# A change to a kernel

A Trainium2 kernel in Tile for eight cores. Each change is traced through the code before it is run; then its result is given, and at the end why.

## The inputs

From the reference program:

~~~python
D_MODEL = 2048
BATCH = 1
SEQ = 256
DEPTH = 1
A_HEADS = 16
A_HEAD_DIM = 128
A_PATTERNS = ((128, 1), (512, 4), (2048, 16))
A_BLOCK = 128
A_WIDTH = A_HEADS * A_HEAD_DIM
B_HEADS = 16
Q_LORA = 512
KV_LORA = 512
QK_NOPE = 128
QK_ROPE = 64
V_HEAD = 128
ROPE_THETA = 10000.0
Q_BLOCK = 128
N_KEYS = 128
N_EXPERTS = N_KEYS * N_KEYS
PEER_HEADS = 8
PEER_QDIM = 256
PEER_TOPK = 16
PEER_CHUNK = 128
LN_EPS = 1e-5
RMS_EPS = 1e-6
ALPHA = (2.0 * DEPTH) ** 0.25
BETA = (8.0 * DEPTH) ** -0.25
NEG = -1e30
IN_SIZES = (A_WIDTH, A_WIDTH, A_WIDTH, Q_LORA, KV_LORA, QK_ROPE, 2 * D_MODEL)
IN_WIDTH = sum(IN_SIZES)
IN_SPLITS = tuple(int(v) for v in np.cumsum(IN_SIZES)[:-1])
kernel_name = 'hybrid_dilated_mla_peer_deepnorm'
~~~

The reference program's inputs, by name, type and shape, before any split over the cores:

~~~text
x: bfloat16 [1, 256, 2048]
w_in: bfloat16 [1, 2048, 11328]
b_gates: bfloat16 [1, 4096]
a_w_out: bfloat16 [1, 2048, 2048]
mla_q_norm: bfloat16 [1, 512]
mla_w_uq: bfloat16 [1, 512, 3072]
mla_kv_norm: bfloat16 [1, 512]
mla_w_ukv: bfloat16 [1, 512, 4096]
mla_w_out: bfloat16 [1, 2048, 2048]
w_out: bfloat16 [1, 2048, 2048]
ln1_g: bfloat16 [1, 2048]
ln1_b: bfloat16 [1, 2048]
peer_w_query: bfloat16 [1, 2048, 2048]
peer_sub_keys_1: bfloat16 [1, 128, 128]
peer_sub_keys_2: bfloat16 [1, 128, 128]
peer_expert_down: bfloat16 [1, 16384, 2048]
peer_expert_up: bfloat16 [1, 16384, 2048]
ln2_g: bfloat16 [1, 2048]
ln2_b: bfloat16 [1, 2048]
~~~

## The kernel

This version passes the check below.

~~~python
import math
import ml_dtypes
import numpy as np
import concourse.bass as bass
import concourse.tile as tile
from concourse import mybir
F32 = mybir.dt.float32
BF = mybir.dt.bfloat16
F16 = mybir.dt.float16
U16 = mybir.dt.uint16
ALU = mybir.AluOpType
AF = mybir.ActivationFunctionType
AX = mybir.AxisListType
GROUPS = [list(range(8))]
ALPHA = 2.0 ** 0.25
KB = 1024
_CORES = ("core_a", "core_b", "hbm")
def input_shard_spec():
    return {
        "a_w_out": (None, None, _CORES),
        "mla_w_uq": (None, None, _CORES),
        "mla_w_ukv": (None, None, _CORES),
        "mla_w_out": (None, None, _CORES),
        "w_out": (None, _CORES, None),
        "peer_w_query": (None, None, _CORES),
        "peer_expert_down": (None, _CORES, None),
        "peer_expert_up": (None, _CORES, None),
    }
def _alibi_tables():
    out = np.zeros((8, 128, 2, 2, 384), dtype=ml_dtypes.bfloat16)
    i = np.arange(256)[:, None]
    j = np.arange(256)[None, :]
    d = i - j
    cnt = ((d >= 0) & (d <= 128)).astype(np.float64)
    cnt += (d >= 0) & (d % 4 == 0)
    cnt += (d >= 0) & (d % 16 == 0)
    for head in range(16):
        slope = 2.0 ** (-8.0 * (head + 1) / 16)
        val = np.where(cnt > 0, -slope * d + np.log(np.maximum(cnt, 0.5)), -1e30)
        hi = val.astype(ml_dtypes.bfloat16)
        lo = np.where(cnt > 0, val - hi.astype(np.float64), 0.0).astype(ml_dtypes.bfloat16)
        for part, m in enumerate((hi, lo)):
            out[head // 2, :, part, head % 2, 0:128] = m[0:128, 0:128]
            out[head // 2, :, part, head % 2, 128:384] = m[128:256, :]
    return out.reshape(8, 128, 1536)
def _rope_table():
    half = 32
    inv = (np.float32(10000.0) ** (-np.arange(half, dtype=np.float32) / half)).astype(np.float32)
    ang = np.arange(256, dtype=np.float32)[:, None] * inv[None, :]
    c = np.cos(ang).T.astype(np.float32)
    s = np.sin(ang).T.astype(np.float32)
    swap = np.zeros((64, 64), np.float32)
    for m in range(64):
        swap[(m + 32) % 64, m] = 1.0
    return np.concatenate(
        [np.concatenate([c, c], 0), np.concatenate([-s, s], 0), swap], 1
    )
def kernel(tc: tile.TileContext, ins: dict, outs: list) -> None:
    nc = tc.nc
    v, sc, te, gp, sy = nc.vector, nc.scalar, nc.tensor, nc.gpsimd, nc.sync
    pid = sy.partition_id()
    pidv = v.partition_id()
    with (
        tc.sbuf_pool(name="arena", bufs=1) as ar,
        tc.sbuf_pool(name="small", bufs=1) as sm,
        tc.sbuf_pool(name="work", bufs=2) as wk,
        tc.psum_pool(name="pmm", bufs=4) as pmm,
        tc.psum_pool(name="plg", bufs=2) as plg,
        tc.psum_pool(name="ptp", bufs=2) as ptp,
    ):
        def at(off, shape, dt, name):
            return ar.tile(shape, dt, name=name, offset=int(off))
        bump = {"p": 36 * KB}
        slots = {}
        def early(shape, dt, name):
            size = int(np.prod(shape[1:])) * mybir.dt.size(dt)
            size = -(-size // 32) * 32
            t = at(bump["p"], shape, dt, name)
            bump["p"] += size
            assert bump["p"] <= 64 * KB, name
            return t
        def early2(shape, dt, name):
            n, offs = slots.setdefault(name, [0, []])
            if n < 2:
                offs.append(bump["p"])
                t = early(shape, dt, f"{name}{n}")
            else:
                t = at(offs[n % 2], shape, dt, f"{name}{n}")
            slots[name][0] += 1
            return t
        def rsqrt(y, x, tmp):
            I32 = mybir.dt.int32
            v.tensor_scalar(tmp.bitcast(I32), x.bitcast(I32), 1, None, op0=ALU.logical_shift_right)
            v.tensor_scalar(y.bitcast(I32), tmp.bitcast(I32), -1.0, 1597463007.0, op0=ALU.mult, op1=ALU.add)
            for _ in range(3):
                v.scalar_tensor_tensor(tmp, y, -0.5, y, op0=ALU.mult, op1=ALU.mult)
                v.tensor_tensor(tmp, tmp, x, op=ALU.mult)
                v.scalar_tensor_tensor(y, tmp, 1.5, y, op0=ALU.add, op1=ALU.mult)
        def mm(name="mm"):
            return pmm.tile([128, 512], F32, name="mm")
        def lg():
            return plg.tile([128, 512], F32, name="lg")
        def xchg(out, in_, **word):
            with tc.collective(replica_groups=GROUPS, shared_outs=[out], sems=1) as cc:
                (s,) = cc.sems
                cc.remote_dma_broadcast_einops(out, in_, remote_sem=s, **word)
                cc.wait_inc(s, 16, acquire=[out])
        class Group:
            def __init__(self, outs):
                self.block = tc.collective(replica_groups=GROUPS, shared_outs=[t[:] for t in outs], sems=len(outs))
                self.cc = self.block.__enter__()
                self.sems = list(self.cc.sems)
            def send(self, out, in_, **word):
                s = self.sems.pop(0)
                self.cc.remote_dma_broadcast_einops(out, in_, remote_sem=s, **word)
                self.cc.wait_inc(s, 16, acquire=[out])
            def close(self):
                self.block.__exit__(None, None, None)
        def load_rows(t, src):
            src = src.rearrange("(k p) c -> p k c", p=128)
            return [lambda k=k: sy.dma_start(out=t[:, k : k + 2], in_=src[:, k : k + 2]) for k in range(0, 16, 2)]
        stack = tc.manual_schedule(
            engines={mybir.EngineType.PE, mybir.EngineType.DVE, mybir.EngineType.Activation, mybir.EngineType.SP}
        )
        stack.__enter__()
        identf = sm.tile([128, 128], F32, name="identf")
        gp.memset(identf[:], 0.0)
        gp.affine_select(
            out=identf[:], in_=identf[:], compare_op=ALU.not_equal, fill=1.0, base=0,
            pattern=[[-1, 128]], channel_multiplier=1,
        )
        identb = sm.tile([128, 128], BF, name="identb")
        identh = sm.tile([128, 128], F16, name="identh")
        onesf = sm.tile([128, 128], F32, name="onesf")
        gp.memset(onesf[:], 1.0 / 2048)
        onesb = sm.tile([128, 2], BF, name="onesb")
        gp.memset(onesb[:], 1.0)
        cmask = sm.tile([128, 128], BF, name="cmask")
        gp.memset(cmask[:], 0.0)
        gp.affine_select(
            out=cmask[:], in_=cmask[:], compare_op=ALU.is_ge, fill=-1e30, base=0,
            pattern=[[-1, 128]], channel_multiplier=1,
        )
        iota16 = sm.tile([128, 16], F16, name="iota16")
        gp.iota(iota16[:], pattern=[[1, 16]], base=0, channel_multiplier=0, allow_small_or_imprecise_dtypes=True)
        xn = at(0, [128, 8, 512], BF, "xn")
        xs = ins["x"][0].rearrange("(c j) (a d) -> a j c d", j=32, a=4)
        for a in range(4):
            (sy if a % 2 == 0 else sc).dma_start(out=xn[32 * a : 32 * a + 32], in_=xs[a])
        w_in = ins["w_in"][0]
        def load_win(t, col, eng=sy):
            src = w_in[:, col].rearrange("(a b j q) c -> a q j b c", a=4, b=8, q=2)
            for a in range(4):
                for q in range(2):
                    eng.dma_start(out=t[32 * a : 32 * a + 32, :, q, :], in_=src[a, q])
        wc = at(96 * KB, [128, 8, 2, 128], BF, "wc")
        load_win(wc[:], bass.ds(pid * 128 + 6144, 128))
        wkr = at(100 * KB, [128, 8, 2, 64], BF, "wkr")
        wqk = [at((102 + 8 * m) * KB, [128, 8, 2, 256], BF, f"wqk{m}") for m in range(2)]
        wv = at(118 * KB, [128, 8, 2, 256], BF, "wv")
        wg = [at((126 + 8 * m) * KB, [128, 8, 2, 256], BF, f"wg{m}") for m in range(2)]
        vrow = sm.tile([4, 128], BF, name="vrow")
        nrow = sm.tile([8, 128], BF, name="nrow")
        gp.dma_start(out=nrow[0:4, :], in_=ins["mla_q_norm"][0].rearrange("(k p) -> k p", k=4))
        gp.dma_start(out=nrow[4:8, :], in_=ins["mla_kv_norm"][0].rearrange("(k p) -> k p", k=4))
        load_win(wkr[:], slice(7168, 7232), gp)
        load_win(wqk[0][:], bass.ds(pid * 256, 256))
        lrow = sm.tile([32, 256], BF, name="lrow")
        for n, nm in enumerate(("ln1_g", "ln1_b", "ln2_g", "ln2_b")):
            sy.dma_start(
                out=lrow[8 * n : 8 * n + 8, :].rearrange("b (a i) -> b a i", a=4),
                in_=ins[nm][0].rearrange("(a b i) -> b a i", a=4, b=8),
            )
        for hf in range(2):
            sy.dma_start(
                out=vrow[2 * hf : 2 + 2 * hf, :],
                in_=ins["b_gates"][0][bass.ds(pid * 256 + 2048 * hf, 256)].rearrange("(m p) -> m p", m=2),
            )
        load_win(wqk[1][:], bass.ds(pid * 256 + 2048, 256))
        load_win(wv[:], bass.ds(pid * 256 + 4096, 256))
        ed = ins["peer_expert_down"][0].rearrange("(e c j) (a d) -> e a j c d", c=4, j=32, a=4)
        EdT, nats = {}, {}
        def load_ed(et):
            nat = at((152, 156, 184, 188, 152, 156, 184, 188, 96, 118, 122, 152, 156, 184, 188, 96)[et] * KB, [128, 4, 512], BF, f"nat{et}")
            for a in range(4):
                sy.dma_start(out=nat[32 * a : 32 * a + 32], in_=ed[et, a])
            nats[et] = nat
        abias = at(149 * KB, [128, 1536], BF, "abias")
        ab_d = nc.inline_tensor(_alibi_tables(), name="c_alibi")
        sy.dma_start(out=abias[:], in_=ab_d[:][bass.ds(pid, 1)].rearrange("o p f -> (o p) f"))
        uq = at(142 * KB, [128, 4, 384], BF, "uq")
        sy.dma_start(out=uq[:], in_=ins["mla_w_uq"][0].rearrange("(k p) c -> p k c", p=128))
        rope_d = nc.inline_tensor(_rope_table(), name="c_rope")
        rope = early([64, 576], F32, "rope")
        sy.dma_start(out=rope[:], in_=rope_d[:])
        ropec, ropes, swp = rope[:, 0:256], rope[:, 256:512], rope[:, 512:576]
        krows = sm.tile([128, 2, 128], BF, name="krows")
        for m in range(2):
            sy.dma_start(out=krows[:, m, :], in_=ins[f"peer_sub_keys_{m + 1}"][0])
        load_ed(0)
        ukv = at(145 * KB, [128, 4, 512], BF, "ukv")
        sy.dma_start(out=ukv[:], in_=ins["mla_w_ukv"][0].rearrange("(k p) c -> p k c", p=128))
        load_win(wg[0][:], bass.ds(pid * 256 + 7232, 256))
        load_ed(1)
        load_win(wg[1][:], bass.ds(pid * 256 + 7232 + 2048, 256))
        awo = at(64 * KB, [128, 16, 256], BF, "awo")
        mwo = at(72 * KB, [128, 16, 256], BF, "mwo")
        wout = at(80 * KB, [128, 2, 2048], BF, "wout")
        wq = at(88 * KB, [128, 8, 2, 256], BF, "wq")
        wq_s = ins["peer_w_query"][0].rearrange("(a b j q) c -> a j b (q c)", a=4, b=8, q=2)
        first = load_rows(awo, ins["a_w_out"][0]) + load_rows(mwo, ins["mla_w_out"][0])
        after = {
            3: [
                lambda k=k, q=q: sy.dma_start(
                    out=wout[:, k, q : q + 512], in_=ins["w_out"][0][128 * k : 128 * k + 128, q : q + 512]
                )
                for q in range(0, 2048, 512)
                for k in range(2)
            ],
            5: [
                lambda a=a, b=b: sy.dma_start(
                    out=wq[32 * a : 32 * a + 32, b : b + 4].rearrange("p b q c -> p b (q c)"), in_=wq_s[a][:, b : b + 4]
                )
                for a in range(4)
                for b in range(0, 8, 4)
            ],
        }
        for f in first:
            f()
        load_ed(2)
        for f in after[3]:
            f()
        load_ed(3)
        chunks = {"n": 0, "limit": 9}
        def blocks(out, lo, src):
            v.transpose(
                out[:].rearrange("p b t q -> p b (t q)").bitcast(F32)[:, :, lo : lo + 32],
                src.bitcast(F32).rearrange("p (b j) -> p b j", j=32),
            )
        def tr_to(n):
            tr(max(0, n - chunks["n"]))
        def tr(n):
            for _ in range(n):
                et, c = divmod(chunks["n"], 4)
                if et >= chunks["limit"]:
                    return
                if c == 0:
                    EdT[et] = at(4 * et * KB, [128, 8, 128, 2], BF, f"EdT{et}")
                blocks(EdT[et], 32 * c, nats[et][:, c, :])
                chunks["n"] += 1
                if c == 3 and et < 4:
                    load_ed(et + 4)
                    for f in after.get(et + 4, ()):
                        f()
                    if et == 3:
                        for n in range(8, 11):
                            load_ed(n)
                elif c == 3 and et < 9:
                    load_ed(et + 7)
        xT = at(160 * KB, [128, 8, 256, 2], BF, "xT")
        for c in range(8):
            blocks(xT, 32 * c, xn[:, c, :])
        v.tensor_copy(identb[:], identf[:])
        vecs = sm.tile([128, 76], F32, name="vecs")
        pst = ptp.tile([128, 1024], BF, name="tp")
        te.transpose(pst[:, 0:8], nrow[:], identb[0:8, 0:8])
        v.tensor_copy(vecs[:, 68:76], pst[:, 0:8])
        gown = sm.tile([128, 1], F32, name="gown")
        v.tensor_copy(gown[:], vecs[:, bass.ds(pidv + 68, 1)])
        bgh = sm.tile([128, 4], F32, name="bgh")
        TILES = [(b, q) for b in range(8) for q in range(2)]
        def proj(out, w, lo, width):
            for n, (b, q) in enumerate(TILES):
                te.matmul(out, w[:, b, q, lo : lo + width], xT[:, b, :, q], start=n == 0, stop=n == 15)
        csend = early([128, 130], F32, "csend")
        ps = mm()
        proj(ps[:, 0:256], wc, 0, 128)
        sc.activation(csend[:, 0:128].bitcast(F16), ps[:, 0:256], AF.Identity, scale=gown[:, 0:1])
        sqc = early([128, 256], BF, "sqc")
        sc.activation(sqc[:], ps[:, 0:256], AF.Square)
        qT = early([128, 2, 256], F16, "qT")
        kT = early([128, 2, 256], F16, "kT")
        vA = early([128, 2, 256], F16, "vA")
        crecv = early([128, 8, 130], F32, "crecv")
        for hh in range(2):
            ps = mm()
            proj(ps[:, 0:256], wqk[0], 128 * hh, 128)
            sc.activation(qT[:, hh, :], ps[:, 0:256], AF.Copy, scale=128.0 ** -0.5)
            if hh == 1:
                ps = lg()
                for t in range(2):
                    te.matmul(
                        ps[:, t : t + 1], sqc[:, 128 * t : 128 * t + 128], onesb[:, 0:1], start=True, stop=True
                    )
                v.tensor_copy(csend[:, 128:130], ps[:, 0:2])
                xchg(crecv[:], csend[:], repeat="R p f -> S p R f")
                v.tensor_copy(identh[:], identf[:])
                sel16f = sm.tile([128, 16], F32, name="sel16f")
                v.tensor_reduce(
                    sel16f[:], identf[:].rearrange("p (r t) -> p t r", t=16), axis=AX.X, op=ALU.add
                )
                sel16 = sm.tile([128, 16], F16, name="sel16")
                v.tensor_copy(sel16[:], sel16f[:])
                tpv = ptp.tile([128, 1024], BF, name="tp")
                te.transpose(tpv[:, 64:68], vrow[:], identb[0:4, 0:4])
                for q in range(2):
                    te.transpose(tpv[:, 32 * q : 32 * q + 32], lrow[:, q::2], identb[0:32, 0:32])
                v.tensor_scalar(bgh[:], tpv[:, 64:68], 0.5, None, op0=ALU.mult)
                v.tensor_copy(
                    vecs[:, 0:64].rearrange("p (n b q) -> p q n b", n=4, q=2),
                    tpv[:, 0:64].rearrange("p (q n b) -> p q n b", q=2, n=4),
                )
                xown = sm.tile([128, 16, 32], F32, name="xown")
                for it in range(2):
                    for q in range(2):
                        v.tensor_scalar(
                            xown[:].rearrange("p (b q) (i t) -> p q i b t", q=2, i=2)[:, q, it],
                            xT[:, :, bass.ds(pidv * 16 + 128 * it, 16), q], ALPHA, None, op0=ALU.mult,
                        )
        for hh in range(2):
            ps = mm()
            proj(ps[:, 0:256], wqk[1], 128 * hh, 128)
            sc.copy(kT[:, hh, :], ps[:, 0:256])
        for t in range(2):
            ps = mm()
            for n, (b, q) in enumerate(TILES):
                te.matmul(
                    ps[:, 0:256], xT[:, b, 128 * t : 128 * t + 128, q], wv[:, b, q, :], start=n == 0, stop=n == 15
                )
            sc.copy(vA[:, t, :], ps[:, 0:256])
        crec = [crecv[:, r, 0:128].bitcast(F16) for r in range(8)]
        ab = abias[:].rearrange("p (s h c) -> p s h c", s=2, h=2)
        asend = [sm.tile([128, 2, 128], F16, name=f"asend{it}") for it in range(2)]
        bsend = [sm.tile([128, 2, 128], F16, name=f"bsend{it}") for it in range(2)]
        qn = early([128, 2, 256], F16, "qn")
        kn = early([128, 2, 256], F16, "kn")
        qr = early([64, 2, 256], F16, "qr")
        krr = early([64, 256], F16, "krr")
        vB = early([128, 2, 256], F16, "vB")
        rms = early([128, 2, 2], F32, "rms")
        rsc = early([128, 2], F32, "rsc")
        units = [(br, hh, it) for it in range(2) for br in "AB" for hh in range(2)]
        state = {}
        def step1(u):
            br, hh, it = units[u]
            L = 128 * (it + 1)
            tk = slice(128 * it, 128 * it + 128)
            ps = lg()
            m = wk.tile([128, 4], F32, name="sm_m")
            if br == "A":
                lo = 0 if it == 0 else 128
                te.matmul(ps[:, 0:L], qT[:, hh, tk], kT[:, hh, 0:L], start=True, stop=False)
                te.matmul(ps[:, 0:L], identb[:], ab[:, 0, hh, lo : lo + L], start=False, stop=False)
                te.matmul(ps[:, 0:L], identb[:], ab[:, 1, hh, lo : lo + L], start=False, stop=True)
                scale = 1.0
            else:
                te.matmul(ps[:, 0:L], qn[:, hh, tk], kn[:, hh, 0:L], start=True, stop=False)
                te.matmul(ps[:, 0:L], qr[:, hh, tk], krr[:, 0:L], start=False, stop=False)
                te.matmul(ps[:, L - 128 : L], identb[:], cmask[:], start=False, stop=True)
                scale = rsc[:, it : it + 1]
            v.reduce_max(m[:, 0:1], ps[:, 0:L], axis=AX.X)
            v.tensor_scalar(m[:, 1:2], m[:, 0:1], scale, -1.0, op0=ALU.mult, op1=ALU.mult)
            e = early2([128, 256], F32, "sm_e")
            sc.activation(e[:, 0:L], ps[:, 0:L], AF.Exp, bias=m[:, 1:2], scale=scale, accum_out=m[:, 2:3])
            state[u] = [m, e]
        def step2(u):
            br, hh, it = units[u]
            L = 128 * (it + 1)
            m, e = state[u]
            v.reciprocal(m[:, 3:4], m[:, 2:3])
            p = early2([128, 256], F16, "sm_p")
            v.tensor_scalar(p[:, 0:L], e[:, 0:L], m[:, 3:4], None, op0=ALU.mult)
            state[u] = p
        def step3(u):
            br, hh, it = units[u]
            L = 128 * (it + 1)
            p = state[u]
            tp = ptp.tile([128, 1024], F16, name="tp")
            for jt in range(it + 1):
                te.transpose(tp[:, 128 * jt : 128 * jt + 128], p[:, 128 * jt : 128 * jt + 128], identh[:])
            pt = early2([128, 256], F16, "sm_pt")
            sc.copy(pt[:, 0:L], tp[:, 0:L])
            state[u] = pt
        def step4(u):
            br, hh, it = units[u]
            pt = state[u]
            vt = vA if br == "A" else vB
            out = (asend if br == "A" else bsend)[it][:, hh, :]
            ps = mm()
            for jt in range(it + 1):
                te.matmul(
                    ps[:, 0:128], vt[:, jt, 128 * hh : 128 * hh + 128], pt[:, 128 * jt : 128 * jt + 128],
                    start=jt == 0, stop=jt == it,
                )
            v.tensor_copy(out, ps[:, 0:128])
        krf = early([64, 256], F32, "krf")
        qrf = early([64, 512], F32, "qrf")
        rt1 = early([64, 512], F32, "rt1")
        rkb = early([128, 256], F32, "rkb")
        def rope_apply(out, src, w, tmp):
            n = w // 256
            ps = mm()
            te.matmul(ps[0:64, 0:w], swp, src, start=True, stop=True)
            def rest():
                v.tensor_tensor(
                    tmp.rearrange("p (n t) -> p n t", n=n), ps[0:64, 0:w].rearrange("p (n t) -> p n t", n=n),
                    ropes.unsqueeze(1).to_broadcast([64, n, 256]), op=ALU.mult,
                )
                gp.tensor_tensor(
                    src.rearrange("p (n t) -> p n t", n=n), src.rearrange("p (n t) -> p n t", n=n),
                    ropec.unsqueeze(1).to_broadcast([64, n, 256]), op=ALU.mult,
                )
                v.tensor_tensor(out, src, tmp, op=ALU.add)
            later.append(rest)
        def f_kr():
            ps = mm()
            proj(ps[0:64, 0:256], wkr, 0, 64)
            sc.copy(krf[:], ps[0:64, 0:256])
        diag = early([128, 256], F32, "diag")
        def f_rms():
            ss = early([128, 2, 2], F32, "ss")
            v.tensor_reduce(
                ss[:], crecv[:, :, 128:130].rearrange("p (g r) t -> p g t r", g=2), axis=AX.X, op=ALU.add,
            )
            rmt = early([128, 2, 2], F32, "rmt")
            v.tensor_scalar(ss[:], ss[:], 1.0 / 512, 1e-6, op0=ALU.mult, op1=ALU.add)
            flat = lambda t: t[:].rearrange("p a b -> p (a b)")
            rsqrt(flat(rms), flat(ss), flat(rmt))
            v.tensor_scalar(rsc[:], rms[:, 0, :], 192.0 ** -0.5, None, op0=ALU.mult)
            for t in range(2):
                v.tensor_scalar(
                    diag[:, 128 * t : 128 * t + 128], identf[:], rms[:, 1, t : t + 1], 2048.0,
                    op0=ALU.mult, op1=ALU.mult,
                )
        def f_qr():
            ps = mm()
            for hh in range(2):
                for k in range(4):
                    te.matmul(
                        ps[0:64, 256 * hh : 256 * hh + 256], uq[:, k, 192 * hh + 128 : 192 * hh + 192],
                        crec[k], start=k == 0, stop=k == 3,
                    )
            sc.copy(qrf[:], ps[0:64, :])
        def f_rkb():
            ps = mm()
            te.matmul(ps[:, 0:256], onesf[:], diag[:], start=True, stop=True)
            sc.copy(rkb[:], ps[:, 0:256])
        def f_qn(hh):
            ps = mm()
            for k in range(4):
                te.matmul(ps[:, 0:256], uq[:, k, 192 * hh : 192 * hh + 128], crec[k], start=k == 0, stop=k == 3)
            sc.copy(qn[:, hh, :], ps[:, 0:256])
        def f_kn(hh):
            ps = mm()
            for k in range(4):
                te.matmul(ps[:, 0:256], ukv[:, k, 256 * hh : 256 * hh + 128], crec[4 + k], start=k == 0, stop=k == 3)
            later.append(lambda: v.tensor_tensor(kn[:, hh, :], ps[:, 0:256], rkb[:], op=ALU.mult))
        ukv_v = ukv[:].rearrange("p k (h c) -> p k h c", h=2)
        def f_v(t):
            ps = mm()
            for k in range(4):
                te.matmul(
                    ps[:, 0:256].rearrange("p (h c) -> p h c", h=2), crec[4 + k][:, 128 * t : 128 * t + 128],
                    ukv_v[:, k, :, 128:256], start=k == 0, stop=k == 3,
                )
            sc.activation(vB[:, t, :], ps[:, 0:256], AF.Copy, scale=rms[:, 1, t : t + 1])
        gates = sm.tile([128, 4, 256], F16, name="gates")
        later, now = [], []
        def f_gate(n):
            hf, m = divmod(n, 2)
            ps = mm()
            proj(ps[:, 0:256], wg[hf], 128 * m, 128)
            th = early2([128, 256], F32, "th")
            sc.activation(th[:], ps[:, 0:256], AF.Tanh, bias=bgh[:, n : n + 1], scale=0.5)
            later.append(lambda: v.tensor_scalar(gates[:, n, :], th[:], 0.5, 0.5, op0=ALU.mult, op1=ALU.add))
        def f_rope():
            rope_apply(qr[:].rearrange("p h t -> p (h t)"), qrf[:], 512, rt1[:])
            rope_apply(krr[:], krf[:], 256, rt1[:, 0:256])
        gv = gates[:].rearrange("p (h m) t -> p h m t", h=2)
        tA, yb = {}, {}
        def small(off, shape, dt, name):
            return at(off * KB, shape, dt, name)
        def f_ya(it):
            ps = mm()
            for m in range(2):
                for k in range(16):
                    te.matmul(
                        ps[:, 128 * m : 128 * m + 128], awo[:, k, 128 * m : 128 * m + 128],
                        arecv[it][:, k // 2, k % 2, :], start=k == 0, stop=k == 15,
                    )
            tA[it] = small(128 + it, [128, 2, 128], F32, f"tA{it}")
            v.tensor_tensor(
                tA[it][:], ps[:, 0:256].rearrange("p (m t) -> p m t", m=2), gv[:, 0, :, 128 * it : 128 * it + 128],
                op=ALU.mult,
            )
        def f_yb(it, ms):
            if it not in yb:
                yb[it] = mm()
            for m in ms:
                for k in range(16):
                    te.matmul(
                        yb[it][:, 128 * m : 128 * m + 128], mwo[:, k, 128 * m : 128 * m + 128],
                        brecv[it][:, k // 2, k % 2, :], start=k == 0, stop=k == 15,
                    )
        def f_t(it):
            tk = slice(128 * it, 128 * it + 128)
            tB = small(130 + it, [128, 2, 128], F32, f"tB{it}")
            v.tensor_tensor(tB[:], yb[it][:, 0:256].rearrange("p (m t) -> p m t", m=2), gv[:, 1, :, tk], op=ALU.mult)
            tT = small(132 + 0.5 * it, [128, 2, 128], F16, f"tT{it}")
            v.tensor_tensor(tT[:], tA[it][:], tB[:], op=ALU.add)
            yb[it] = tT
        def f_mix(it):
            tT = yb[it]
            ms = small(144 + 4 * it, [128, 8, 2, 4, 32], F16, f"ms{it}")
            for a in range(4):
                ps = mm()
                for k in range(2):
                    te.matmul(ps[:], tT[:, k, :], wout[:, k, 512 * a : 512 * a + 512], start=k == 0, stop=k == 1)
                src = ps[:].rearrange("p (b j q) -> p b q j", j=32, q=2)
                if it == 1 or a % 2 == 0:
                    sc.copy(ms[:, :, :, a, :], src)
                else:
                    v.tensor_copy(ms[:, :, :, a, :], src)
            group.send(mr[it][:], ms[:].rearrange("p b q a j -> p (b q a j)"), rearrange="R (S t) f -> S (R t) f")
        def flush():
            for f in later:
                f()
            later.clear()
        KT = sm.tile([128, 2, 128], BF, name="KT")
        def f_keys():
            tp = ptp.tile([128, 1024], BF, name="tp")
            for m in range(2):
                te.transpose(tp[:, 128 * m : 128 * m + 128], krows[:, m, :], identb[:])
            v.tensor_copy(KT[:].rearrange("p m k -> p (m k)"), tp[:, 0:256])
        fill = [
            [f_kr, f_qr, f_rkb, lambda: f_qn(0), lambda: f_qn(1), lambda: f_kn(0), lambda: f_kn(1)],
            [flush, f_rope, flush, lambda: f_v(0), lambda: f_gate(0)], [lambda: f_v(1), f_keys],
            [lambda: f_gate(1)], [lambda: f_gate(2)], [lambda: f_gate(3)], [lambda: f_ya(0)],
            [lambda: f_yb(0, (0, 1)), lambda: f_t(0)], [lambda: f_mix(0)], [],
        ]
        arecv = [at((168 + 4 * it) * KB, [128, 8, 2, 128], F16, f"arecv{it}") for it in range(2)]
        brecv = [at((176 + 4 * it) * KB, [128, 8, 2, 128], F16, f"brecv{it}") for it in range(2)]
        mr = [at((102 + 4 * it) * KB, [128, 2048], F16, f"mr{it}") for it in range(2)]
        hT = [at((110 + 4 * it) * KB, [128, 8, 16, 16], F16, f"hT{it}") for it in range(2)]
        rrecv = [sm.tile([128, 48], F16, name=f"rrecv{it}") for it in range(2)]
        group = Group([*arecv, *brecv, *mr, *hT, rrecv[0]])
        def send_y(recv, mine):
            group.send(
                recv[:].rearrange("p r h t -> p r (h t)"), mine[:].rearrange("p h t -> p (h t)"),
                repeat="R p f -> S p R f",
            )
        sends = {3: (arecv[0], asend[0]), 5: (brecv[0], bsend[0]), 7: (arecv[1], asend[1]), 9: (brecv[1], bsend[1])}
        f_rms()
        for u in range(10):
            if 1 <= u <= 8:
                step2(u - 1)
            if u < 8:
                step1(u)
            if u != 1:
                now, later[:] = list(later), []
            if u in (3, 5, 7, 8, 9):
                step4(u - 2)
            if u in sends:
                send_y(*sends[u])
            for f in fill[u]:
                f()
            tr((0, 0, 1, 2, 2, 1, 1, 1, 0, 0)[u])
            for f in now:
                f()
            if u in (2, 4, 6):
                step4(u - 2)
            if 1 <= u <= 8:
                step3(u - 1)
            tr((0, 0, 1, 2, 2, 1, 1, 1, 0, 0)[u])
        warm = sm.tile([128, 1], F32, name="warm")
        sc.activation(warm[:], onesf[:, 0:1], AF.Sqrt)
        f_ya(1)
        iot = at(140 * KB, [128, 128, 16], F16, "iot")
        gp.iota(iot[:], pattern=[[1, 128], [0, 16]], base=0, channel_multiplier=0, allow_small_or_imprecise_dtypes=True)
        chunks["limit"] = 16
        tr_to(18)
        def norm_sums(r, r2off, svoff, name):
            r2 = small(r2off, [128, 16, 16], F32, f"r2_{name}")
            sv = small(svoff, [128, 32], F32, f"sv_{name}")
            sc.activation(r2[:], r[:], AF.Square)
            v.tensor_reduce(sv[:, 0:16], r[:].rearrange("p b t -> p t b"), axis=AX.X, op=ALU.add)
            v.tensor_reduce(sv[:, 16:32], r2[:].rearrange("p b t -> p t b"), axis=AX.X, op=ALU.add)
            return r2, sv
        def norm_apply(r, r2, svs, mvoff, n, name, last):
            mv = small(mvoff, [128, 4, 16], F32, f"mv_{name}")
            ps = lg()
            for k, sv in enumerate(svs):
                te.matmul(ps[:, 0:32], onesf[:], sv, start=k == 0, stop=k == len(svs) - 1)
            v.tensor_copy(mv[:, 0, :], ps[:, 0:16])
            v.tensor_tensor(mv[:, 2, :], mv[:, 0, :], mv[:, 0, :], op=ALU.mult)
            v.scalar_tensor_tensor(mv[:, 2, :], ps[:, 16:32], 1e-5, mv[:, 2, :], op0=ALU.add, op1=ALU.subtract)
            sc.activation(mv[:, 3, :], mv[:, 2, :], AF.Sqrt)
            g = vecs[:, 32 * n : 32 * n + 16].unsqueeze(2).to_broadcast([128, 16, 16])
            bvec = vecs[:, 32 * n + 16 : 32 * n + 32].unsqueeze(2).to_broadcast([128, 16, 16])
            v.tensor_tensor(r[:], r[:], mv[:, 0:1, :].to_broadcast([128, 16, 16]), op=ALU.subtract)
            v.tensor_tensor(r2[:], r[:], g, op=ALU.mult)
            v.reciprocal(mv[:, 3, :], mv[:, 3, :])
            v.tensor_tensor(r2[:], r2[:], mv[:, 3:4, :].to_broadcast([128, 16, 16]), op=ALU.mult)
            last(r2, bvec)
        h32 = sm.tile([128, 2, 16, 16], F32, name="h32")
        xown_v = xown[:].rearrange("p b (i t) -> p b i t", i=2)
        ln1 = {}
        def ln1_gather(it):
            ps = lg()
            for b in range(16):
                te.matmul(
                    ps[:, 16 * b : 16 * b + 16], mr[it][:, 128 * b : 128 * b + 128], sel16[:], start=True, stop=True
                )
            rowt = small(133 + it, [128, 16, 16], F32, f"rowt{it}")
            v.tensor_tensor(
                rowt[:], ps[:, 0:256].rearrange("p (b t) -> p b t", b=16), xown_v[:, :, it, :], op=ALU.add,
            )
            ln1[it] = (rowt, *norm_sums(rowt, 135 + it, 137 + it, f"a{it}"))
        def ln1_apply(it):
            rowt, r2, sv = ln1[it]
            hs = small(139 + 0.5 * it, [128, 16, 16], F16, f"hs{it}")
            def ln1_last(tmp, bvec):
                v.tensor_tensor(hs[:], tmp[:], bvec, op=ALU.add)
            norm_apply(rowt, r2, [sv[:]], 137.25 + it, 0, f"a{it}", ln1_last)
            group.send(
                hT[it][:].rearrange("p r b t -> p r (b t)"), hs[:].rearrange("p b t -> p (b t)"),
                repeat="R p f -> S p R f",
            )
        def keep_h(it):
            v.tensor_tensor(
                h32[:, it], ln1[it][1][:], vecs[:, 16:32].unsqueeze(2).to_broadcast([128, 16, 16]), op=ALU.add
            )
        ln1_gather(0)
        tr_to(20)
        ln1_apply(0)
        f_yb(1, (0, 1))
        f_t(1)
        f_mix(1)
        tr_to(36)
        def query(it):
            base = 128 + 6 * it
            qs = small(base, [128, 2, 128], F16, f"qs{it}")
            ps = mm()
            for m in range(2):
                for n, (b, q) in enumerate(TILES):
                    te.matmul(
                        ps[:, 128 * m : 128 * m + 128].rearrange("p (r t) -> p r t", r=8),
                        wq[:, b, q, 128 * m : 128 * m + 128], hT[it][:, :, n, :], start=n == 0, stop=n == 15,
                    )
            sc.copy(qs[:].rearrange("p m t -> p (m t)"), ps[:, 0:256])
            return qs
        def scores(it, qs):
            base = 128 + 6 * it
            ps = lg()
            for m in range(2):
                te.matmul(ps[:, 128 * m : 128 * m + 128], qs[:, m, :], KT[:, m, :], start=True, stop=True)
            S0 = small(base + 1, [128, 2, 128], F32, f"S0{it}")
            sc.copy(S0[:].rearrange("p n k -> p (n k)"), ps[:, 0:256])
            S1 = small(base + 2, [128, 2, 128], F32, f"S1{it}")
            top = sm.tile([128, 2, 16], F32, name=f"top{it}")
            tix = sm.tile([128, 2, 16], U16, name=f"tix{it}")
            for n in range(2):
                v.max(top[:, n, 0:8], S0[:, n, :])
                v.max_index(tix[:, n, 0:8], top[:, n, 0:8], S0[:, n, :])
                v.match_replace(out=S1[:, n, :], in_to_replace=top[:, n, 0:8], in_values=S0[:, n, :], imm_value=-3.0e38)
                v.max(top[:, n, 8:16], S1[:, n, :])
                v.max_index(tix[:, n, 8:16], top[:, n, 8:16], S1[:, n, :])
            tixf = sm.tile([128, 2, 16], F16, name=f"tixf{it}")
            v.tensor_copy(tixf[:], tix[:])
            C0 = small(base + 3, [128, 16, 16], F32, f"C0{it}")
            v.tensor_tensor(
                C0[:], top[:, 0, :].unsqueeze(2).to_broadcast([128, 16, 16]),
                top[:, 1, :].unsqueeze(1).to_broadcast([128, 16, 16]), op=ALU.add,
            )
            C1 = small(base + 4, [128, 256], F32, f"C1{it}")
            ts = sm.tile([128, 16], F32, name=f"ts{it}")
            pos = sm.tile([128, 16], U16, name=f"pos{it}")
            cf = C0[:].rearrange("p a b -> p (a b)")
            v.max(ts[:, 0:8], cf)
            v.max_index(pos[:, 0:8], ts[:, 0:8], cf)
            v.match_replace(out=C1[:], in_to_replace=ts[:, 0:8], in_values=cf, imm_value=-3.0e38)
            v.max(ts[:, 8:16], C1[:])
            v.max_index(pos[:, 8:16], ts[:, 8:16], C1[:])
            return tixf, ts, pos
        def decode(it, tixf, ts, pos):
            base = 128 + 6 * it
            rinfo = sm.tile([128, 3, 16], F16, name=f"rinfo{it}")
            gz = sm.tile([128, 4], F32, name=f"gz{it}")
            ge = sm.tile([128, 16], F32, name=f"ge{it}")
            v.tensor_scalar(gz[:, 0:1], ts[:, 0:1], -1.0, None, op0=ALU.mult)
            sc.activation(ge[:], ts[:], AF.Exp, bias=gz[:, 0:1], accum_out=gz[:, 1:2])
            pu = sm.tile([128, 2, 16], U16, name=f"pu{it}")
            pf = sm.tile([128, 2, 16], F16, name=f"pf{it}")
            v.tensor_scalar(pu[:, 0], pos[:], 4, None, op0=ALU.logical_shift_right)
            v.tensor_scalar(pu[:, 1], pos[:], 15, None, op0=ALU.bitwise_and)
            v.tensor_copy(pf[:], pu[:])
            eq = small(base + 5, [128, 2, 16, 16], F16, f"eq{it}")
            v.tensor_tensor(
                eq[:], pf[:].unsqueeze(3).to_broadcast([128, 2, 16, 16]),
                iota16[:].unsqueeze(1).unsqueeze(1).to_broadcast([128, 2, 16, 16]), op=ALU.is_equal,
            )
            v.tensor_tensor(eq[:], eq[:], tixf[:].unsqueeze(2).to_broadcast([128, 2, 16, 16]), op=ALU.mult)
            with nc.allow_low_precision("one-hot pick of an integer below 128"):
                v.tensor_reduce(rinfo[:, 0:2, :], eq[:], axis=AX.X, op=ALU.add)
            v.reciprocal(gz[:, 2:3], gz[:, 1:2])
            v.tensor_scalar(rinfo[:, 2, :], ge[:], gz[:, 2:3], None, op0=ALU.mult)
            return rinfo
        def route(it, rinfo):
            rsend = sm.tile([16, 8, 48], F16, name=f"rsend{it}")
            tp = ptp.tile([128, 1024], F16, name="tp")
            for q in range(3):
                te.transpose(tp[0:16, 128 * q : 128 * q + 128], rinfo[:, q, :], identh[:])
            v.tensor_copy(
                rsend[:].rearrange("k s (q t) -> k s q t", q=3),
                tp[0:16, 0:384].rearrange("k (q s t) -> k s q t", q=3, s=8),
            )
            (xchg if it else group.send)(rrecv[it][:], rsend[:], rearrange="R p S f -> S (R p) f")
            if it == 0:
                group.close()
            return rrecv[it]
        def onehots(it, rrecv):
            oh2 = small(144, [128, 128, 16], F16, f"oh2{it}")
            oh1 = small(148, [128, 128, 16], F16, f"oh1{it}")
            def rb(q):
                return rrecv[:, 16 * q : 16 * q + 16].unsqueeze(1).to_broadcast([128, 128, 16])
            v.tensor_tensor(oh2[:], rb(1), iot[:], op=ALU.is_equal)
            v.tensor_tensor(oh1[:], rb(0), iot[:], op=ALU.is_equal)
            v.tensor_tensor(oh1[:], oh1[:], rb(2), op=ALU.mult)
            return oh2, oh1
        def gate_matrix(it, oh2, oh1):
            gs = small(176 + 4 * it, [128, 8, 16, 16], F16, f"gs{it}")
            for tg in range(4):
                ps = mm()
                for u in range(4):
                    t = 4 * tg + u
                    te.matmul(ps[:, 128 * u : 128 * u + 128], oh2[:, :, t], oh1[:, :, t], start=True, stop=True)
                src = ps[:].rearrange("p (u s i) -> p s i u", u=4, s=8)
                dst = gs[:, :, :, 4 * tg : 4 * tg + 4]
                if tg % 2 == 0:
                    sc.copy(dst, src)
                else:
                    v.tensor_copy(dst, src)
            G = Gs[it]
            send_G[it](
                G[:].rearrange("p r i t -> p r (i t)"), gs[:].rearrange("p s i t -> p s (i t)"),
                rearrange="R p S f -> S p R f",
            )
            return G
        Gs = [small(184 + 4 * it, [128, 8, 16, 16], F16, f"G{it}") for it in range(2)]
        AT = [small(160 + 4 * it, [128, 16, 8, 16], F16, f"AT{it}") for it in range(2)]
        Eu = {}
        ETS = [*range(8, 14), 14, 15, 1, 2, 0, 3, 4, 5, 6, 7]
        def load_up(lo, hi):
            for et in ETS[lo:hi]:
                off = (96, 100, 104, 118, 122, 152, 156, 0)[et] if et < 8 else 64 + 4 * (et - 8)
                Eu[et] = at(off * KB, [128, 2048], BF, f"Eu{et}")
                for q in range(0, 2048, 512):
                    sy.dma_start(
                        out=Eu[et][:, q : q + 512],
                        in_=ins["peer_expert_up"][0][128 * et : 128 * et + 128, q : q + 512],
                    )
        def down(it, g, after={}):
            ps = mm()
            for et in range(4 * g, 4 * g + 4):
                o = ps[:, 128 * (et % 4) : 128 * (et % 4) + 128].rearrange("p (r t) -> p r t", r=8)
                for n, (b, q) in enumerate(TILES):
                    te.matmul(o, EdT[et][:, b, :, q], hT[it][:, :, n, :], start=n == 0, stop=n == 15)
                after.get(et - 4 * g, lambda: None)()
            sc.activation(AT[it][:, 4 * g : 4 * g + 4].rearrange("p e r t -> p (e r t)"), ps[:], AF.Gelu)
        def weigh(it, G):
            Gv = G[:].rearrange("p r i t -> p i r t")
            for q in range(4):
                d = AT[it][:, 4 * q : 4 * q + 4]
                v.tensor_tensor(d, d, Gv[:, 4 * q : 4 * q + 4], op=ALU.mult)
        def up(it, c, ys, n0):
            ps = mm()
            for et in ETS:
                te.matmul(
                    ps[:].rearrange("p (a f) -> p a f", a=4), AT[it][:, et].rearrange("p r t -> p (r t)"),
                    Eu[et][:].rearrange("p (a c f) -> p c a f", a=4, c=4)[:, c], start=et == ETS[0], stop=et == ETS[-1],
                )
            dst = ys[:, n0 : n0 + 4].rearrange("p (b q) a j -> p q a b j", q=2)
            src = ps[:].rearrange("p (a b j q) -> p q a b j", a=4, b=2, q=2)
            sc.copy(dst[:, 0], src[:, 0])
            v.tensor_copy(dst[:, 1], src[:, 1])
        def send(it, c, n, ys):
            yr = yrs[it, c]
            last.send(yr[:], ys[:].rearrange("p n a j -> p (n a j)"), rearrange="R (S t) f -> S (R t) f")
            return yr
        def gather(it, c, n, yr, rfin, r2, sv):
            ps = lg()
            w = 4 * n
            for b in range(w):
                te.matmul(
                    ps[:, 16 * b : 16 * b + 16], yr[:, 128 * b : 128 * b + 128], sel16[:], start=True, stop=True,
                )
            r = rfin[:, 4 * c : 4 * c + w, :]
            v.scalar_tensor_tensor(
                r, h32[:, it, 4 * c : 4 * c + w, :], ALPHA, ps[:, 0 : 16 * w].rearrange("p (b t) -> p b t", b=w),
                op0=ALU.mult, op1=ALU.add,
            )
            q = r2[:, 4 * c : 4 * c + w, :]
            sc.activation(q, r, AF.Square)
            v.tensor_reduce(sv[:, c, 0:16], r.rearrange("p b t -> p t b"), axis=AX.X, op=ALU.add)
            v.tensor_reduce(sv[:, c, 16:32], q.rearrange("p b t -> p t b"), axis=AX.X, op=ALU.add)
        out_v = outs[0][0].rearrange("(i r t) (a f) -> i a t r f", i=2, r=8, a=8)
        def ln2(it, rfin, r2, svs):
            base = 128 + 4 * it
            oT = small(base + 3, [128, 4, 2, 16, 2], BF, f"oT{it}")
            def last(tmp, bvec):
                for q in range(2):
                    v.tensor_tensor(
                        oT[:].rearrange("p c s t q -> p q s c t")[:, q],
                        tmp[:].rearrange("p (s c q) t -> p q s c t", s=2, q=2)[:, q],
                        bvec.rearrange("p (s c q) t -> p q s c t", s=2, q=2)[:, q], op=ALU.add,
                    )
            norm_apply(rfin, r2, svs, base + 2.5, 1, f"b{it}", last)
            oN = small(base + 3.5, [128, 256], BF, f"oN{it}")
            v.transpose(oN[:].bitcast(F32), oT[:].rearrange("p c s t q -> p (c s t q)").bitcast(F32))
            return oN
        def finish(it, oN):
            orc = orcs[it]
            last.send(orc[:], oN[:], repeat="R p f -> S p R f")
            for a in range(8):
                (sy if it == 0 else (sy, sc, sy, sc, sy, sc, gp, gp)[a]).dma_start(out=out_v[it, a], in_=orc[16 * a : 16 * a + 16])
        send_G = {0: xchg}
        load_up(0, 1)
        qs0 = query(0)
        got = {}
        def second():
            ln1_gather(1)
            tr(2)
        down(0, 0, {0: lambda: got.update(a=scores(0, qs0)), 3: second})
        down(0, 1, {1: lambda: ln1_apply(1)})
        tr(64)
        load_up(1, 6)
        down(0, 2)
        qs1 = query(1)
        load_up(6, 16)
        got.update(i=decode(0, *got["a"]))
        for it in range(2):
            keep_h(it)
        down(0, 3)
        def routed():
            got.update(r=route(0, got["i"]))
            got.update(a=scores(1, qs1))
        down(1, 0, {0: routed})
        oh = onehots(0, got["r"])
        ri1 = decode(1, *got["a"])
        down(1, 1)
        down(1, 2, {0: lambda: got.update(g=gate_matrix(0, *oh)), 3: lambda: got.update(r=route(1, ri1))})
        G0 = got["g"]
        weigh(0, G0)
        oh = onehots(1, got["r"])
        down(1, 3)
        yrs = {
            (i, c): small(off, [128, 512 * n], F16, f"yr{i}{c}")
            for i, c, n, off in ((0, 0, 4, 4), (1, 0, 2, 8), (1, 2, 1, 10), (1, 3, 1, 11))
        }
        orcs = [small(12 + 4 * it, [128, 8, 256], BF, f"orc{it}") for it in range(2)]
        last = Group([Gs[1], yrs[0, 0], yrs[1, 0], yrs[1, 2], orcs[0], yrs[1, 3], orcs[1]])
        send_G[1] = last.send
        sc.activation(warm[:], onesf[:, 0:1], AF.Sqrt)
        ys = small(168, [128, 16, 4, 32], F16, "ys0")
        for c in range(4):
            up(0, c, ys, 4 * c)
            if c == 1:
                G1 = gate_matrix(1, *oh)
            if c == 2:
                weigh(1, G1)
        yr = send(0, 0, 4, ys)
        rf = [small(128 + 4 * it, [128, 16, 16], F32, f"rfin{it}") for it in range(2)]
        r2 = [small(129 + 4 * it, [128, 16, 16], F32, f"r2_b{it}") for it in range(2)]
        sv = [small(130 + 4 * it, [128, 4, 32], F32, f"sv_b{it}") for it in range(2)]
        ysa = small(172, [128, 8, 4, 32], F16, "ys1a")
        up(1, 0, ysa, 0)
        gather(0, 0, 4, yr, rf[0], r2[0], sv[0])
        up(1, 1, ysa, 4)
        yra = send(1, 0, 2, ysa)
        oN = ln2(0, rf[0], r2[0], [sv[0][:, 0]])
        ysb = small(174, [128, 4, 4, 32], F16, "ys1b")
        up(1, 2, ysb, 0)
        yrb = send(1, 2, 1, ysb)
        finish(0, oN)
        gather(1, 0, 2, yra, rf[1], r2[1], sv[1])
        ysc = small(175, [128, 4, 4, 32], F16, "ys1c")
        up(1, 3, ysc, 0)
        yrc = send(1, 3, 1, ysc)
        gather(1, 2, 1, yrb, rf[1], r2[1], sv[1])
        gather(1, 3, 1, yrc, rf[1], r2[1], sv[1])
        oN = ln2(1, rf[1], r2[1], [sv[1][:, c] for c in (0, 2, 3)])
        finish(1, oN)
        last.close()
        stack.__exit__(None, None, None)
~~~

## The check

Each version is built for the chip and then run in the instruction-level simulator with its race detector on. The run must end, and the outputs must be finite and agree with the reference within bounds. A version can fail by a data race, a semaphore race, a deadlock, NaN or inf, wrong values, a read of memory that it has not written, or a refusal by the build. The simulator fills memory that was never written with NaN and refuses most reads of bytes that still belong to an earlier tile. Tile gives a tile its slot at its first write; tiles of one tag take their slots in the order in which the code first writes them, while other ready work may be reordered; a deadlock over slots is found when the kernel is built.

## Change 1, to the kernel above

~~~diff
--- before.py
+++ after.py
@@ -257,6 +257,12 @@
                             load_ed(n)
                 elif c == 3 and et < 9:
                     load_ed(et + 7)
+        heat = onesf[:].bitcast(BF)
+        def spin(n):
+            ps = lg()
+            for _ in range(n):
+                te.matmul(ps[:, 0:256], heat[:, 0:128], heat, start=True, stop=True)
+        spin(34)
         xT = at(160 * KB, [128, 8, 256, 2], BF, "xT")
         for c in range(8):
             blocks(xT, 32 * c, xn[:, c, :])
@@ -564,21 +570,21 @@
                 send_y(*sends[u])
             for f in fill[u]:
                 f()
-            tr((0, 0, 1, 2, 2, 1, 1, 1, 0, 0)[u])
+            tr((0, 0, 1, 2, 2, 1, 1, 1, 1, 1)[u])
             for f in now:
                 f()
             if u in (2, 4, 6):
                 step4(u - 2)
             if 1 <= u <= 8:
                 step3(u - 1)
-            tr((0, 0, 1, 2, 2, 1, 1, 1, 0, 0)[u])
+            tr((0, 0, 1, 2, 2, 1, 1, 1, 1, 1)[u])
         warm = sm.tile([128, 1], F32, name="warm")
         sc.activation(warm[:], onesf[:, 0:1], AF.Sqrt)
         f_ya(1)
         iot = at(140 * KB, [128, 128, 16], F16, "iot")
         gp.iota(iot[:], pattern=[[1, 128], [0, 16]], base=0, channel_multiplier=0, allow_small_or_imprecise_dtypes=True)
         chunks["limit"] = 16
-        tr_to(18)
+        tr_to(22)
         def norm_sums(r, r2off, svoff, name):
             r2 = small(r2off, [128, 16, 16], F32, f"r2_{name}")
             sv = small(svoff, [128, 32], F32, f"sv_{name}")
@@ -615,7 +621,7 @@
             v.tensor_tensor(
                 rowt[:], ps[:, 0:256].rearrange("p (b t) -> p b t", b=16), xown_v[:, :, it, :], op=ALU.add,
             )
-            ln1[it] = (rowt, *norm_sums(rowt, 135 + it, 137 + it, f"a{it}"))
+            ln1[it] = (rowt, *norm_sums(rowt, 142 + it, 137 + it, f"a{it}"))
         def ln1_apply(it):
             rowt, r2, sv = ln1[it]
             hs = small(139 + 0.5 * it, [128, 16, 16], F16, f"hs{it}")
@@ -630,13 +636,15 @@
             v.tensor_tensor(
                 h32[:, it], ln1[it][1][:], vecs[:, 16:32].unsqueeze(2).to_broadcast([128, 16, 16]), op=ALU.add
             )
+        spin(13)
         ln1_gather(0)
-        tr_to(20)
+        spin(13)
+        tr_to(24)
         ln1_apply(0)
         f_yb(1, (0, 1))
         f_t(1)
         f_mix(1)
-        tr_to(36)
+        tr_to(42)
         def query(it):
             base = 128 + 6 * it
             qs = small(base, [128, 2, 128], F16, f"qs{it}")
@@ -661,9 +669,13 @@
             tix = sm.tile([128, 2, 16], U16, name=f"tix{it}")
             for n in range(2):
                 v.max(top[:, n, 0:8], S0[:, n, :])
+            for n in range(2):
+                v.match_replace(out=S1[:, n, :], in_to_replace=top[:, n, 0:8], in_values=S0[:, n, :], imm_value=-3.0e38)
+            for n in range(2):
                 v.max_index(tix[:, n, 0:8], top[:, n, 0:8], S0[:, n, :])
-                v.match_replace(out=S1[:, n, :], in_to_replace=top[:, n, 0:8], in_values=S0[:, n, :], imm_value=-3.0e38)
+            for n in range(2):
                 v.max(top[:, n, 8:16], S1[:, n, :])
+            for n in range(2):
                 v.max_index(tix[:, n, 8:16], top[:, n, 8:16], S1[:, n, :])
             tixf = sm.tile([128, 2, 16], F16, name=f"tixf{it}")
             v.tensor_copy(tixf[:], tix[:])
@@ -710,7 +722,7 @@
             tp = ptp.tile([128, 1024], F16, name="tp")
             for q in range(3):
                 te.transpose(tp[0:16, 128 * q : 128 * q + 128], rinfo[:, q, :], identh[:])
-            v.tensor_copy(
+            sc.copy(
                 rsend[:].rearrange("k s (q t) -> k s q t", q=3),
                 tp[0:16, 0:384].rearrange("k (q s t) -> k s q t", q=3, s=8),
             )
@@ -831,16 +843,14 @@
             ln1_gather(1)
             tr(2)
         down(0, 0, {0: lambda: got.update(a=scores(0, qs0)), 3: second})
-        down(0, 1, {1: lambda: ln1_apply(1)})
+        down(0, 1, {3: lambda: ln1_apply(1)})
         tr(64)
         load_up(1, 6)
         down(0, 2)
+        got.update(i=decode(0, *got["a"]))
+        down(0, 3)
         qs1 = query(1)
         load_up(6, 16)
-        got.update(i=decode(0, *got["a"]))
-        for it in range(2):
-            keep_h(it)
-        down(0, 3)
         def routed():
             got.update(r=route(0, got["i"]))
             got.update(a=scores(1, qs1))
@@ -848,9 +858,11 @@
         oh = onehots(0, got["r"])
         ri1 = decode(1, *got["a"])
         down(1, 1)
-        down(1, 2, {0: lambda: got.update(g=gate_matrix(0, *oh)), 3: lambda: got.update(r=route(1, ri1))})
+        down(1, 2, {1: lambda: got.update(g=gate_matrix(0, *oh)), 3: lambda: got.update(r=route(1, ri1))})
         G0 = got["g"]
         weigh(0, G0)
+        for it in range(2):
+            keep_h(it)
         oh = onehots(1, got["r"])
         down(1, 3)
         yrs = {
~~~

### Trace

1. The hunks in diff order.
 - `heat`/`spin`: a bitcast of `onesf` and new PE matmuls into tag `lg` (2 PSUM buffers), with `spin(34)` before the `xT` blocks.
 - The two `tr(...)` tuples: entries for u = 8 and 9 go from 0 to 1, twice per trip.
 - `tr_to(18)` becomes `tr_to(22)`.
 - `norm_sums(rowt, 135 + it, ...)` becomes `142 + it`: the arena bytes of `r2_a0` and `r2_a1`.
 - `spin(13)` on each side of `ln1_gather(0)`; `tr_to(20)` becomes 24 and `tr_to(36)` becomes 42.
 - `scores`: DVE order of `max`, `match_replace` and `max_index` over `top`, `tix`, `S0`, `S1`.
 - `route`: the PSUM to `rsend` copy moves from DVE to ACT.
 - `ln1_apply(1)` moves from callback 0,1:1 to 0,1:3. `decode(0)` and `down(0, 3)` now precede `query(1)`. `keep_h` leaves that place.
 - `gate_matrix(0)` moves from callback 0 to 1, and `keep_h` now follows `weigh(0, G0)`.

2. `spin`. `onesf` is [128,128] F32, so `heat` is [128,256] BF16. Its bytes come from `gp.memset(onesf[:], 1.0 / 2048)`, issued earlier; 2^-11 splits into a zero half and a finite half, so there is no NaN. `heat[:, 0:128]` is a 128-column stationary operand and `heat` a 256-column moving operand; the output uses 1 KiB of one 2 KiB bank. Is a PSUM tile that nobody reads a trap for tag `lg`? Its only accessors are the matmuls of that one spin, so it is released when they finish. Each has `start=True`; nothing accumulates. Around `ln1_gather(0)` the tag's order is spin, gather, spin, `norm_apply`. The gather's bank is read by the `rowt` add on DVE, and that add needs nothing from the second spin. Closed.

3. The `tr` counts. Old total in the loop: 2·(1+2+2+1+1+1) = 16. New total: 20, then 22, 24, 42. Chunk 15 still falls in u = 7 and loads nats 7, 8, 9 and 10. Chunks 16 to 19 read nat4, loaded after chunk 3, and write `EdT4` at 16..20 KiB, clear of `xn` (0..8) and of `early` (36 on). Limit 9 allows chunks up to 35. Chunk 19 calls `load_ed(11)` at 152 KiB, where nat4 has just had its last read. Chunks 36 to 41 write `EdT9` at 36 KiB and `EdT10` at 40 KiB, over `early` tiles. Is any of those still to be read? The last use is that of `vA` in `step4(5)` at u = 7, before `tr_to(42)`. nat9 and nat10 were issued at chunk 15. Closed.

4. The new place of `r2`. `small(off, ...)` is `at(off * KB, ...)`. `r2_a0` is [128,16,16] F32 = 256·4 = 1024 bytes, so it covers 142..143 KiB; `r2_a1` covers 143..144 KiB. What else lies there? `uq` at 142 KiB is 4·384·2 = 3072 bytes, to 145 KiB, last read in `f_qn`/`f_qr`, early in the loop. `ms0` begins at 144 KiB, so it touches neither. The remaining one is `iot = at(140 * KB, [128, 128, 16], F16, "iot")`: 128·16·2 = 4096 bytes, 140..144 KiB. Both `r2` tiles lie wholly inside `iot`.

5. Is `iot` dead by then? It is written by `gp.iota(iot[:], ...)`, which the code puts before `ln1_gather(0)`. It is read in `onehots` by `v.tensor_tensor(oh2[:], rb(1), iot[:], op=ALU.is_equal)` and the matching `oh1` line. `onehots(0, got["r"])` runs after `down(1, 0, ...)`, and `onehots(1, ...)` after `weigh(0, G0)`. Both come long after `ln1_gather(0)`. So `iot` is live across the first write of both `r2` tiles. At the old place, 135..137 KiB, no such overlap existed.

6. What happens to the overlap? A tile's release depends on all its accessors, so `iot`'s bytes are freed only after the `onehots(1)` reads on DVE. `sc.activation(r2[:], r[:], AF.Square)` is the first write of `r2_a0` and needs 142..143 KiB. If `iot` holds its bytes, that ACT write waits for `onehots(1)`. PE, DVE, Activation and SP are under `manual_schedule`, so DVE keeps the written order: next comes `v.tensor_reduce(sv[:, 16:32], r2[:]...)`, which needs that very write, and `onehots(1)` stands far behind it. ACT waits on DVE and DVE on ACT: a cycle.

7. Could the order be turned round, `gp` not being among the manual engines, so that the iota takes its bytes after `r2`? Then `iot` would wait for both `r2` tiles to be released, whose last reader is `keep_h`, through `ln1[it][1][:]`. After the change `keep_h(0)` and `keep_h(1)` stand after `weigh(0, G0)` on DVE, hence after `oh = onehots(0, got["r"])`, which reads `iot`. `onehots(0)` waits for the iota, the iota for `keep_h`, and `keep_h` stands behind `onehots(0)` on the same in-order engine. That is a cycle as well, so neither allocation order can be completed.

8. Why the move and the shift go together: `scores(1)` writes `S01` at 135 KiB and `S11` at 136 KiB, which would collide with the old `r2` places once `keep_h` comes later. The shift removes that collision and creates the one with `iot`.

9. The rest.
 - `scores`: `S0` is not altered, `max_index` still sees the first eight of `top`, and the second `max` reads `S1` after its `match_replace`. Same values.
 - `route`: the Trainium skill lets ScalarE read PSUM in any dtype at element alignment; the destination `rsend` is SBUF. Legal.
 - `ln1_apply(1)` at callback 3 still precedes `query(1)`. The group's sends keep their order mr0, hT0, mr1, hT1, rrecv0; the nine semaphores match.
 - `eq0` at 133 KiB covers `rowt0`, last used in `ln1_apply(0)`; `qs1` at 134 KiB covers `rowt1`, last used in `ln1_apply(1)`. Both are earlier in the code.
 - `gate_matrix(0)` at callback 1 still gets `oh` made before `down(1, 1)`. Closed.

10. Weighing. One fault stands: `r2_a0` and `r2_a1` inside live `iot`, with a wait cycle in either order of allocation. It does not depend on timing, and a slot deadlock is found at the build, before any value is computed. If the overlap were instead let through, `onehots` would read another tile's bytes, which would be a stale read or wrong values; this is less likely, since the allocator makes a later tile wait for release. The forecast is a deadlock.

Verdict before the run: it deadlocks (chance of passing: 3 in 100).

### Result

The version deadlocked.

~~~text
concourse.bass_interp.DeadlockException: Deadlock detected!
Tile r2_a0_1101 (needed by I-1103, InstActivation from kernel.py::591) is waiting for a slot of tag 'offset=145408 bytes=1024 bufs=1 align_bytes=32' of pool 'arena' (bufs=1); live tiles on the bytes of that tag's free slots: iot_1062.
Tile nat12_1122 (needed by I-1123, InstDMACopy from kernel.py::186) is waiting for a slot of tag 'offset=159744 bytes=4096 bufs=1 align_bytes=32' of pool 'arena' (bufs=1); all of that tag's slots are held by nat5_763.
If the tiles on a line above must be live at the same time, raise bufs= for their tag or give some of them another tag.
If tiles on the same bytes must be live at the same time, give one of them other bytes, for example with offset= or a larger ring window.
Core 0, ins I-1105, InstTensorReduce from kernel.py::593 deadlocked waiting for instruction I-1103, InstActivation from kernel.py::591 to complete in instruction I-1105
Core 0, ins I-1120, InstStreamTranspose from kernel.py::236 deadlocked waiting for instruction I-1105, InstTensorReduce from kernel.py::593 to start in instruction I-1120
Core 0, ins I-1121, InstStreamTranspose from kernel.py::236 deadlocked waiting for instruction I-1120, InstStreamTranspose from kernel.py::236 to start in instruction I-1121
Core 0, ins I-1124, InstDMACopy from kernel.py::186 deadlocked waiting for instruction I-1123, InstDMACopy from kernel.py::186 to start in instruction I-1124
Core 0, ins I-1125, InstDMACopy from kernel.py::186 deadlocked waiting for instruction I-1124, InstDMACopy from kernel.py::186 to start in instruction I-1125
Core 0, ins I-1130, InstMatmult from kernel.py::599 deadlocked waiting for instruction I-1105, InstTensorReduce from kernel.py::593 to complete in instruction I-1130
Core 0, ins I-1131, InstTensorCopy from kernel.py::600 deadlocked waiting for instruction I-1130, InstMatmult from kernel.py::599 to complete in instruction I-1131
[cut]
~~~

## Trying a fix

Steps 4 to 6 found it: I-1103 is the Square that first writes `r2_a0` at 145408 bytes (142 KiB), held by `iot_1062`; I-1105 is the reduction behind it. `nat12_1122`, waiting for `nat5_763`, is downstream. `r2_a0` and `r2_a1` need bytes free until the later `keep_h`.

~~~diff
--- before.py
+++ after.py
@@ -622,5 +622,5 @@
                 rowt[:], ps[:, 0:256].rearrange("p (b t) -> p b t", b=16), xown_v[:, :, it, :], op=ALU.add,
             )
-            ln1[it] = (rowt, *norm_sums(rowt, 142 + it, 137 + it, f"a{it}"))
+            ln1[it] = (rowt, *norm_sums(rowt, 126 + it, 137 + it, f"a{it}"))
         def ln1_apply(it):
             rowt, r2, sv = ln1[it]
~~~

The two 1 KiB tiles now cover 126 to 128 KiB. Only `wg[0]` used those bytes, and its last read is `f_gate(1)` at u = 3; `nat10` and `Eu4` end at 126 KiB and `tA0` starts at 128. So `r2` can live until the late `keep_h`, clear of `iot`, `S01` and `S11`. The total does not grow. The remaining risk is a fault elsewhere in the change that the deadlock hid, but the recounted sends, transposes and PSUM tags show none. Chance of passing: 90 in 100.

The patched version passed the check.

The run confirms that with `126 + it` the build completes and the outputs agree in the check; it was not run on a chip. The patch cures the fault for the check and keeps every other line of the change, giving up nothing that it set out to do. `100 + it` would also clear `iot`, but would make the `Eu1` load wait for the late `keep_h`. No hunk was tested alone, so none is proven by itself.

## Why change 1 failed

The deciding rule, from the code and the message, is that a tile placed at an offset waits until every earlier tile on those bytes is released. Before the change, `r2` sat at 135 to 137 KiB, clear of `iot`, and the earlier `keep_h` released it before `scores(1)` wrote `S01` and `S11` there.

On a chip. The build stops while the instructions are being ordered, so no program exists and nothing reaches a chip.

The trace in hindsight. The forecast of a deadlock was right. Steps 4 to 6 decided it: the byte ranges, the life of `iot`, and the ACT/DVE cycle.

Step 6 has one slip: "next comes `v.tensor_reduce(sv[:, 16:32], r2[:]...)`". The next DVE instruction in `norm_sums` is the reduce of `r` into `sv[:, 0:16]`, which does not need `r2`; the reduce over `r2` follows it. The cycle stands.

Step 7's other order, `r2` before the iota, was not run; the message shows `iot` first. Step 10's doubt about an overlap let through is settled: the build made the later tile wait. The recounts in steps 3, 8 and 9 hold, and the patched version, which alters only the `142 + it` of the change, passed.

To carry over. When a tile with a fixed offset is moved, list every tile on its new bytes and the last use of each. If the last use of a tile written earlier stands behind work that needs the moved tile's first write, on an engine in written order, the slot wait cannot end. A tile written later on those bytes waits in the same way for the last use of the moved tile.
